# A change to a kernel

A Trainium2 kernel in raw Bass. Each change is traced through the code before it is run; then its result is given, and at the end why.

## The inputs

From the reference program:

~~~python
D_MODEL = 2048
BATCH = 1
SEQ = 1024
DEPTH = 1
DEC_BATCH = 8
DEC_SEQ = 16
PAST_LEN = 512
CHUNK = 64
QBLOCK = 128
D_ATTN = D_MODEL // 2
D_CONV = D_MODEL - D_ATTN
N_HEADS = 8
HEAD_DIM = D_ATTN // N_HEADS
N_KV_HEADS = 2
KV_GROUP = N_HEADS // N_KV_HEADS
KV_DIM = N_KV_HEADS * HEAD_DIM
N_IDX_HEADS = 16
IDX_DIM = 64
TOPK_MAX = 256
CONV_WIDTH = 3
RMS_EPS = 1e-6
SPLIT_SIZES = (D_ATTN, KV_DIM, KV_DIM, D_ATTN, N_IDX_HEADS * IDX_DIM, IDX_DIM, N_IDX_HEADS,
               D_CONV, D_CONV, D_CONV, D_CONV)
D_PROJ = 3 * D_ATTN + 2 * KV_DIM + N_IDX_HEADS * IDX_DIM + IDX_DIM + N_IDX_HEADS + D_CONV * 3
kernel_name = "hybrid_dsa_shortconv_stream_step"
_drawn_inputs = setup_inputs
def setup_inputs(seed: int = 0) -> dict:
    key = jax.random.key(seed)
    ks = jax.random.split(key, 12)
    f32 = jnp.float32
    return {
        "x_prompt": jax.random.normal(ks[0], (BATCH, SEQ, D_MODEL), f32),
        "x_sample": jax.random.normal(ks[1], (DEC_BATCH, DEC_SEQ, D_MODEL), f32),
        "cache_k": jax.random.normal(ks[2], (DEPTH, DEC_BATCH, PAST_LEN, N_KV_HEADS, HEAD_DIM), f32),
        "cache_v": jax.random.normal(ks[3], (DEPTH, DEC_BATCH, PAST_LEN, N_KV_HEADS, HEAD_DIM), f32),
        "cache_idx_k": jax.random.normal(ks[4], (DEPTH, DEC_BATCH, PAST_LEN, IDX_DIM), f32),
        "state_conv": jax.random.normal(ks[5], (DEPTH, DEC_BATCH, CONV_WIDTH - 1, D_CONV), f32),
        "g_pre": 1.0 + 0.05 * jax.random.normal(ks[6], (DEPTH, D_MODEL), f32),
        "w_in": jax.random.normal(ks[7], (DEPTH, D_MODEL, D_PROJ), f32) * D_MODEL ** -0.5,
        "w_conv": jax.random.normal(ks[8], (DEPTH, CONV_WIDTH, D_CONV), f32) * CONV_WIDTH ** -0.5,
        "w_out": jax.random.normal(ks[9], (DEPTH, D_MODEL, D_MODEL), f32) * D_MODEL ** -0.5,
        "g_post": 1.0 + 0.05 * jax.random.normal(ks[10], (DEPTH, D_MODEL), f32),
    }
def setup_inputs(seed=0):
    import zlib
    import numpy as np
    out = dict(_drawn_inputs(seed))
    spreads = {}
    factors = {}
    for name, (base, spread) in spreads.items():
        noise = np.random.default_rng([zlib.crc32(name.encode()), seed]).standard_normal(out[name].shape)
        drawn = base * np.exp(spread * noise) if base else spread * noise
        out[name] = __import__('jax').numpy.asarray(drawn.astype(out[name].dtype))
    for name, factor in factors.items():
        out[name] = (out[name] * factor).astype(out[name].dtype)
    return out
~~~

## The kernel

This version passes the check below. Parts that the changes do not touch are left out, as marked.

~~~python
from contextlib import ExitStack
import concourse.bass as bass
from concourse import mybir
F32 = mybir.dt.float32
F32R = mybir.dt.float32r
BF16 = mybir.dt.bfloat16
ALU = mybir.AluOpType
ACT = mybir.ActivationFunctionType
AX_X = mybir.AxisListType.X
P = 128
D = 2048
KT = D // P
SEQ, NB, NS = 1024, 8, 16
PAST = 512
T_A, T_B = 512 + NB * NS, 512
# ... lines 16 to 19 left out
HD, IH, ID = 128, 16, 64
TOPK = 256
KEYS_S = PAST + NS
HALF_S = KEYS_S // 2
TOPK_S = min(TOPK, KEYS_S // 4)
PAD_S = -TOPK_S % 8
ROUNDS, ROUNDS_S = TOPK // 8, (TOPK_S + PAD_S) // 8
SCALE = HD ** -0.5
EPS = 1e-6
NEG_MASK = -1e30
NEG_LATER = -3.0e38
NEG_TAKEN = -3.4e38
# ... lines 32 to 45 stand in the diff
PHASE_START = (0, NP, OUT_A, OUT_B)
PHASE_LAST = (NP - 1, OUT_A - 1, OUT_B - 1, NT - 1)
SLOTS = 8
PER = KT // SLOTS
# ... lines 50 to 68 left out
    return sum(1 for x in TURN if x < n and TILES[x][1] in kinds and group in (None, TILES[x][0]))
def block_column(b):
    return P * b + (P if b >= 4 else 0)
def group_of(b):
    return "A" if b < 4 else "B"
def pieces(b):
    n = P * (b + 1)
# ... lines 76 to 86 stand in the diff
        out += [(("IKS", b), 2), (("HS", b, 0), 2), (("SEL", b, 0), 0), (("HS", b, 1), 2), (("SEL", b, 1), 0)]
    return out + [(("ISCS",), 1)] + [(("TK", "s", r), 2) for r in range(0, ROUNDS_S, 2)]
def softmax_steps(group, us):
    out = []
    blocks = range(4) if group == "A" else range(4, 8)
    units = [(b, kv) for kv in range(2) for b in blocks]
    for i, (b, kv) in enumerate(units):
        if i == 0:
            out += [(("KK", group, 0), 2), (("QQ", *units[0]), 2)]
        if b == blocks[0]:
            out += [(("VV", group, kv), 1)]
        n = P * (b + 1)
        out += [(("S", b, kv, h), ((n + 60) / 960 + n / 1920 + 0.6) / us) for h in range(4)]
        if i + 1 < len(units):
# ... lines 101 to 107 stand in the diff
def stream_softmax_steps():
    out = [(("QQS",), 1), (("KS", 0), 3)]
# ... lines 110 to 128 stand in the diff
TAIL = SLOTS * NT
SIDE = timetable()
ORDER = [s for slot in sorted(SIDE) for s in SIDE[slot]]
NTH = {}
for _s in ORDER:
    NTH[_s] = sum(1 for x in NTH if x[0] == _s[0])
POSITION = {s: i for i, s in enumerate(ORDER)}
def before(step, kind):
    return sum(1 for s in ORDER[:POSITION[step]] if s[0] == kind)
AHEAD = 10
SLOT_OF = {s: slot for slot in SIDE for s in SIDE[slot]}
LOADING = ("IK", "QI", "QS", "IKS", "KK", "VV", "QQ", "QQS", "KS", "SS", "NX", "FIN")
def released_by(step):
    kind, n = step[0], NTH[step]
    same = [s for s in ORDER if s[0] == kind]
    before_it = ORDER[:POSITION[step]]
    if kind in ("KS", "QI") and n > 0:
        return same[n - 1]
    if kind == "KK" and n > 0:
# ... lines 148 to 159 stand in the diff
        return ("ZS",)
# ... lines 161 to 167 stand in the diff
    group = step[1] if kind in ("IK", "KK", "VV") else group_of(step[1]) if kind in ("QI", "QQ") else "A"
    return SLOTS * (tile_number(group, *source) + 1) + 5
LOADS = {}
# ... lines 171 to 177 stand in the diff
MASKS_A = sum(1 for b in MASKS if b == "s" or b < 4)
UNITS_A = sum(1 for s in ORDER if s[0] == "ZZ" and s[1] < 4)
UNITS = sum(1 for s in ORDER if s[0] == "ZZ")
HEADS_A = 2 * sum(1 for s in ORDER if s[0] == "HEAD" and s[1] < 4)
# ... lines 182 to 184 left out
PT_A = sum(1 for s in ORDER if s[0] == "PT" and s[1] < 4)
UNITS_X = [(i, j) for i in range(5) for j in range(4)] + [(5 + i, j) for j in range(4) for i in range(4)]
NX_A, NX_B = 20, 16
def build(nc, x_prompt, x_sample, cache_k, cache_v, cache_idx_k, state_conv, g_pre, w_in, w_conv, w_out, g_post,
          y_prompt, y_sample, new_k_p, new_v_p, new_ik_p, conv_p, new_k_s, new_v_s, new_ik_s, conv_s):
    def scratch(name, rows, cols=T_ALL, dt=F32):
        return nc.dram_tensor(name, (rows, cols), dt).ap()
# ... lines 192 to 194 left out
    z_og = scratch("z_og", T_A, D)
# ... lines 196 to 198 left out
    xs = x_sample.rearrange("b t d -> (b t) d")
    ys = y_sample.rearrange("b t d -> (b t) d")
    def token_rows(prompt, streams, i):
        if i == 4:
            return streams
        r = P * (i if i < 4 else i - 1)
        return prompt[r:r + P]
    with ExitStack() as ctx:
        def semaphores(names):
            return tuple(ctx.enter_context(nc.semaphore(name)) for name in names.split())
        def semaphore_ring(name, k):
            return [ctx.enter_context(nc.semaphore(f"{name}{i}")) for i in range(k)]
# ... lines 211 to 213 left out
        (sem_x_ssq, sem_x_ms, sem_x_rt, sem_x_rdy, sem_x_read, sem_x_tr, sem_x_hi, sem_x_lo, sem_cs_out, sem_z_hi,
# ... lines 215 to 221 left out
        (sem_kk_ld, sem_kk_hi, sem_kk_lo, sem_vv_ld, sem_vv_hi, sem_vv_lo, sem_qq_hi, sem_qq_lo, sem_s_pe, sem_s_max,
         sem_s_nb, sem_s_exp, sem_s_norm, sem_pt_pe, sem_pt_hi, sem_pt_lo, sem_pv_pe, sem_z_dve) = semaphores(
            "kk_ld kk_hi kk_lo vv_ld vv_hi vv_lo qq_hi qq_lo s_pe s_max s_nb s_exp s_norm pt_pe pt_hi pt_lo pv_pe "
            "z_dve")
        (sem_z_out, sem_qqs_ld, sem_ks_tr, sem_ks_cp, sem_ss_pe, sem_ss_max, sem_ss_nb, sem_ss_exp, sem_ss_norm,
         sem_ps_tr, sem_ps_cp, sem_pvs_pe, sem_vs_dve, sem_zs_out) = semaphores(
            "z_out qqs_ld ks_tr ks_cp ss_pe ss_max ss_nb ss_exp ss_norm ps_tr ps_cp pvs_pe vs_dve zs_out")
        (sem_o_ms, sem_o_rt, sem_o_rs, sem_fin, sem_fin_out, sem_dve_chain, sem_pool_chain) = semaphores(
            "o_ms o_rt o_rs fin fin_out dve_chain pool_chain")
        sem_w_ld = semaphore_ring("w_ld", RING)
        sem_evac = semaphore_ring("evac", 2)
        sem_ev_rdy = semaphore_ring("ev_rdy", 2)
        sem_ev_out = semaphore_ring("ev_out", 2)
        sem_nat_out = semaphore_ring("nat_out", 2)
        sem_x_ld = semaphore_ring("x_ld", 4)
        sem_z_ld = semaphore_ring("z_ld", 4)
        sem_qq_ld = semaphore_ring("qq_ld", 2)
        sem_iks_ld = semaphore_ring("iks_ld", 2)
        sem_ksk_ld = semaphore_ring("ksk_ld", 2)
        sem_ksv_ld = semaphore_ring("ksv_ld", 1)
        sem_ksm_ld = semaphore_ring("ksm_ld", 2)
        sem_fx_ld = semaphore_ring("fx_ld", 2)
        def sb(name, shape, dt=F32, stack=ctx):
            return stack.enter_context(nc.sbuf_tensor(name, shape, dt))
        act_hi = sb("act_hi", [P, KT, T_A], F32R)
        act_lo = sb("act_lo", [P, KT, T_A], F32R)
        w_raw = sb("w_raw", [P, RING, KT // 2, P])
# ... lines 249 to 266 left out
        cs = sb("cs", [P, 8, 2 + 2 * NB])
# ... lines 268 to 275 left out
        o_stat = [stat[:, 24 + 5 * i:29 + 5 * i] for i in range(4)]
        attention = ExitStack()
        F = sb("F", [P, 4096], F32, attention)
        raw = sb("raw", [P, 1024], F32, attention)
        qraw = sb("qraw", [P, 1024], F32, attention)
        keys_hi = sb("keys_hi", [P, 1024], F32R, attention)
        keys_lo = sb("keys_lo", [P, 1024], F32R, attention)
# ... lines 283 to 291 left out
        sga = sb("sga", [P, 2, 512], F32, attention)
        zat = sb("zat", [P, 512], F32, attention)
        xh = [(F[:, 0:1024], F[:, 1024:2048]), (F[:, 2048:3072], F[:, 3072:4096]),
              (conv[:, 0:1024], conv[:, 1024:2048]), (raw[:], qraw[:])]
        qs_v = F[0:ID, 0:2048].rearrange("p (b h q) -> p b h q", b=NB, h=IH)
# ... lines 297 to 306 stand in the diff
        p_all = F[:, :].rearrange("p (h s) -> p h s", h=4)
        attention.close()
        o_nat = sb("o_nat", [P, 4, D])
        fin_o = sb("fin_o", [P, 2, D])
        fin_x = sb("fin_x", [P, 2, D])
        ps = ctx.enter_context(nc.psum_tensor("ps", [P, 8, 512], F32))
        block = ctx.enter_context(nc.Block())
        def tile_view(n):
            a = 2 * (n % 2)
            if TILES[n][0] == "A":
                return ps[:, a:a + 2, 0:T_A // 2], lambda t: t[:, 0:T_A].rearrange("p (a n) -> p a n", a=2)
            return ps[:, a, 0:T_B], lambda t: t[:, 0:T_B]
# ... lines 319 to 324 stand in the diff
        @block.sync
        def _(sp):
            def spilled(group, kind, index):
                done = EV_SPILLS[tile_number(group, kind, index)]
                sp.wait_ge(sem_ev_out[0], 16 * done[0])
                sp.wait_ge(sem_ev_out[1], 16 * done[1])
            def load_weights(h):
                if h < 2 * NT:
                    sp.wait_ge(sem_w_lo, max(h - RING + 1, 0))
                    _, kind, _, col = TILES[h // 2]
                    src = (w_out_v if kind == "o" else w_in_v)[:, KT // 2 * (h % 2):KT // 2 * (h % 2 + 1), col:col + P]
                    sp.dma_start(w_raw[:, h % RING], src).then_inc(sem_w_ld[h % RING], 16)
            def load_x(i):
                buf = xh[i % 5 % 4] if i < 5 else xh[i - 5]
                slot = i % 5 % 4 if i < 5 else i - 5
                if i == 4:
                    sp.wait_ge(sem_x_read, 1)
                if i in (5, 6):
                    sp.wait_ge(sem_sel_pe, 2 * NB)
# ... lines 344 to 349 left out
                for c in range(2):
                    sp.dma_start(buf[c], rows[:, 1024 * c:1024 * (c + 1)]).then_inc(sem_x_ld[slot], 16)
# ... lines 352 to 363 left out
            def spill(n):
                group, kind, index, _ = TILES[n]
# ... lines 366 to 388 left out
            def index_loads(step):
# ... lines 390 to 402 left out
                elif kind == "QI":
# ... lines 404 to 411 left out
                    src = z_qi[:, block_column(b):block_column(b) + P].rearrange("(h d) t -> d h t", d=ID)
# ... lines 413 to 415 left out
                elif kind == "QS":
# ... lines 417 to 422 left out
                    for j in range(2):
                        for h in range(8):
                            row = ID + 8 * j + h
                            src = z_kiwi[row:row + 1, 512:T_A].rearrange("o (b q) -> (o q) b", q=NS)
# ... lines 427 to 429 left out
                elif kind == "IKS":
                    b = step[1]
                    sp.wait_ge(sem_x_read, 5)
# ... lines 433 to 435 left out
            def softmax_loads(step):
                kind, n = step[0], NTH[step]
                if kind == "KK":
                    _, group, kv = step
                    spilled(group, "k", 1)
                    sp.wait_ge(sem_vv_lo, n)
                    sp.wait_ge(sem_ik_lo, 1 if group == "A" else 2)
                    sp.wait_ge(sem_x_read, 9)
                    for c, src in enumerate(key_columns(z_k[P * kv:P * kv + P], group)):
                        sp.dma_start(raw[:, 512 * c:512 * c + 512], src).then_inc(sem_kk_ld, 16)
                elif kind == "VV":
                    _, group, kv = step
# ... lines 448 to 450 left out
                    sp.dma_start(raw[:, 0:P * nt].rearrange("p (t d) -> p t d", t=nt),
                                 new_v_p[0, 0][0:P * nt, kv].rearrange("(t p) d -> p t d", p=P)
                                 ).then_inc(sem_vv_ld, 16)
# ... lines 454 to 460 stand in the diff
                    sp.wait_ge(sem_qq_lo, max(n - 1, 0))
                    sp.wait_ge(sem_z_dve, max(n - 1, 0))
# ... lines 463 to 468 stand in the diff
                    sp.dma_start(sga[:, u].rearrange("p (h t) -> p h t", h=4),
                                 z_ga[512 * kv:512 * kv + 512, c:c + P].rearrange("(h d) t -> d h t", d=P)
                                 ).then_inc(sem_qq_ld[u], 16)
                    sp.dma_start(msk[:, u, 0:w], z_mask[P * b:P * b + P, 0:w]).then_inc(sem_qq_ld[u], 16)
                elif kind == "QQS":
                    sp.wait_ge(sem_qq_lo, UNITS_A)
                    sp.wait_ge(sem_vv_lo, 2)
                    for b in range(NB):
                        c = 512 + NS * b
                        sp.dma_start(qraw[:, P * b:P * b + P].rearrange("p (h q) -> p h q", h=8),
                                     z_q[:, c:c + NS].rearrange("(h d) q -> d h q", d=P)).then_inc(sem_qqs_ld, 16)
                    sp.dma_start(z_s, z_ga[:, 512:T_A].rearrange("(h d) t -> d h t", d=P)).then_inc(sem_qqs_ld, 16)
# ... lines 481 to 487 stand in the diff
                    sp.wait_ge(sem_s_max, 4 * UNITS_A)
                    sp.wait_ge(sem_ss_max, max(b - 1, 0))
                    for h in range(8):
                        sp.dma_start(msk[NS * h:NS * h + NS, b % 2, 0:KEYS_S],
                                     z_mask[8 * P + NS * b:8 * P + NS * (b + 1), 0:KEYS_S]
                                     ).then_inc(sem_ksm_ld[b % 2], 16)
# ... lines 494 to 502 stand in the diff
                if kind == "CHUNKS" or (kind == "TK" and last_rounds(step)):
                    b = step[1]
                    m = MASKS.index(b)
                    w, r = (KEYS_S, 8 * P) if b == "s" else (P * (b + 1), P * b)
                    sp.wait_ge(sem_mask, m + 1)
                    sp.dma_start(z_mask[r:r + P, 0:w], msk[:, 0, 0:w]).then_inc(sem_mask_out, 16)
                elif kind == "ZZ":
                    _, b, kv = step
                    c = block_column(b)
                    sp.wait_ge(sem_z_dve, n + 1)
                    sp.dma_start(z_mix[512 * kv:512 * kv + 512, c:c + P].rearrange("(h d) t -> d h t", d=P),
                                 zat[:].rearrange("p (h t) -> p h t", h=4)).then_inc(sem_z_out, 16)
                elif kind == "ZS":
                    sp.wait_ge(sem_vs_dve, NB)
# ... lines 517 to 535 stand in the diff
                load_x(i)
            load_weights(0)
            load_weights(1)
            load_x(4)
            load_weights(2)
            for j in range(3):
                sp.dma_start(wcv[:, j], w_conv[0, j].rearrange("(c p) -> p c", p=P),
                             allow_slow_non_contiguous=True).then_inc(sem_wcv_ld, 16)
            for c in range(8):
                sp.dma_start(st[:, c], state_conv[0][:, :, P * c:P * (c + 1)].rearrange("b j p -> p (b j)"),
                             allow_slow_non_contiguous=True).then_inc(sem_st_ld, 16)
            for slot in range(TAIL + 1):
# ... lines 548 to 565 left out
                if n and s == 2 and TILES[n - 1][1] in SPILLED:
                    spill(n - 1)
                if n and s == 4 and TILES[n - 1][1] in TURNED:
                    store_turned(n - 1)
# ... lines 570 to 591 stand in the diff
            sp.wait_ge(sem_z_out, 16 * UNITS)
            sp.wait_ge(sem_zs_out, 16)
            spilled("B", "ga", 7)
# ... lines 595 to 619 left out
        def _(pe):
            def transpose(out, in_):
                return nc.tensor.transpose(out, in_, ident[0:in_.shape[0], 0:in_.shape[0]])
            def norm_unit(m):
# ... lines 624 to 631 left out
                for r in range(4):
                    c = P * (4 * (j % 2) + r)
                    last = transpose(ps[:, 4 + m % 4, P * r:P * r + P], half[:, c:c + P])
# ... lines 635 to 671 left out
            def score_product(b, bank, operands):
                k, c = pieces(b)
                for x in range(k):
                    for i, (lhs, rhs) in enumerate(operands):
                        last = nc.tensor.matmul(ps[:, bank + x, 0:c], lhs, rhs[:, c * x:c * (x + 1)],
                                                start=(i == 0), stop=(i == len(operands) - 1))
                return last
            def index_step(step):
# ... lines 680 to 682 left out
                    pe.wait_ge(sem_ik_lo, NTH["IK", group_of(b)] + 1)
                    pe.wait_ge(sem_qi_lo, NTH["QI", b, hp // 4] + 1)
# ... lines 685 to 693 left out
                elif kind == "IKS":
# ... lines 695 to 698 left out
                    for t in range(4):
                        last = transpose(ps[0:ID, 4, P * t:P * t + P], iknat[:, b % 2, t])
                    last.then_inc(sem_iks_tr, 1)
                elif kind == "HS":
# ... lines 703 to 706 left out
                    for x in range(2):
                        lhs = qs_v[:, b, 8 * j:8 * j + 8].rearrange("p h q -> p (h q)")
                        last = nc.tensor.matmul(ps[:, 4 + x, 0:HALF_S], lhs, ikt[:, HALF_S * x:HALF_S * (x + 1)],
                                                start=True, stop=True)
                    last.then_inc(sem_hs_pe, 1)
                elif kind == "SEL":
                    _, b, j = step
                    pe.wait_ge(sem_hs_r, n + 1)
                    for x in range(2):
                        last = nc.tensor.matmul(ps[:, 6 + x, 0:HALF_S], sel[:, 112 - NS * b:112 - NS * b + P],
                                                r_s[:, HALF_S * x:HALF_S * (x + 1)], start=(n == 0), stop=(n == 2 * NB - 1))
                    last.then_inc(sem_sel_pe, 1)
            def value_product(p, j, count):
                pe.wait_ge(sem_pt_lo, p + 1)
                for i, (lhs, rhs) in enumerate(((v_hi, pt_hi), (v_hi, pt_lo), (v_lo, pt_hi))):
                    last = nc.tensor.matmul(ps[:, 4, :], lhs[:, P * j:P * j + P], rhs[:, p % 2],
                                            start=(j == 0 and i == 0), stop=(j == count - 1 and i == 2))
                last.then_inc(sem_pv_pe, 1)
            def softmax_step(step):
                kind, n = step[0], NTH[step]
                if kind == "S":
                    _, b, kv, h = step
# ... lines 729 to 742 stand in the diff
                    pe.wait_ge(sem_s_norm, 4 * (u + 1))
                    pe.wait_ge(sem_vv_lo, NTH["VV", group_of(b), kv] + 1)
                    pe.wait_ge(sem_pt_lo, max(n - 1, 0))
                    for h in range(4):
                        last = transpose(ps[:, 6 + n % 2, P * h:P * h + P], p_all[:, h, P * j:P * j + P])
                    last.then_inc(sem_pt_pe, 1)
# ... lines 749 to 753 left out
                elif kind == "KS":
                    b = step[1]
                    pe.wait_ge(sem_ksk_ld[b % 2], 16 * (b // 2 + 1))
                    pe.wait_ge(sem_z_dve, UNITS_A)
                    pe.wait_ge(sem_ps_cp, max(b - 1, 0))
                    for kv in range(2):
                        for t in range(4):
                            last = transpose(ps[:, 4 + kv, P * t:P * t + P], knat[:, t, P * kv:P * kv + P])
                    last.then_inc(sem_ks_tr, 1)
                elif kind == "SS":
                    b = step[1]
                    pe.wait_ge(sem_ks_cp, b + 1)
                    pe.wait_ge(sem_qqs_ld, 16 * (NB + 2))
                    pe.wait_ge(sem_vs_dve, b)
                    pe.wait_ge(sem_pt_lo, PT_A)
                    for kv in range(2):
                        for x in range(2):
                            last = nc.tensor.matmul(ps[64 * kv:64 * kv + 64, 6 + x, 0:HALF_S],
                                                    qraw[:, P * b + 64 * kv:P * b + 64 * kv + 64],
                                                    kts[:, kv, HALF_S * x:HALF_S * (x + 1)], start=True, stop=True)
                    last.then_inc(sem_ss_pe, 1)
                elif kind == "PS":
                    b = step[1]
                    pe.wait_ge(sem_ss_norm, b + 1)
                    pe.wait_ge(sem_ks_cp, min(b + 2, NB))
                    for t in range(4):
                        transpose(ps[:, 4, P * t:P * t + P], p_s[:, P * t:P * t + P])
                    transpose(ps[0:NS, 5, 0:P], p_s[:, PAST:KEYS_S]).then_inc(sem_ps_tr, 1)
                elif kind == "VS":
                    b = step[1]
                    pe.wait_ge(sem_ps_cp, b + 1)
                    pe.wait_ge(sem_ksv_ld[0], 32 * (b + 1))
                    pe.wait_ge(sem_ss_max, b + 1)
# ... lines 787 to 793 stand in the diff
            for m in range(NX_A):
                norm_unit(m)
            for slot in range(TAIL):
                n, s = divmod(slot, SLOTS)
# ... lines 798 to 808 left out
        def _(act):
# ... lines 810 to 816 left out
            def squares(i):
                slot = i % 5 % 4 if i < 5 else i - 5
                act.wait_ge(sem_x_ld[slot], 32 * (1 + (i >= 4) + (i >= 5 and slot == 0)))
# ... lines 820 to 889 left out
                    act.wait_ge(sem_ik_ld, 32 if step[1] == "A" else 96)
# ... lines 891 to 895 left out
                    act.wait_ge(sem_head_pe, 2 * before(step, "HEAD"))
# ... lines 897 to 912 left out
            def softmax_step(step):
                kind, n = step[0], NTH[step]
                if kind == "KK":
                    w = 512 if step[1] == "A" else 1024
                    act.wait_ge(sem_kk_ld, (16, 32, 64, 96)[n])
                    act.wait_ge(sem_s_pe, 16 * n)
                    act.wait_ge(sem_head_pe, HEADS_A if n < 2 else HEADS)
                    copy(keys_hi[:, 0:w], raw[:, 0:w]).then_inc(sem_kk_hi, 1)
                elif kind == "VV":
                    w = 512 if step[1] == "A" else 1024
                    act.wait_ge(sem_vv_ld, 16 * (n + 1))
                    act.wait_ge(sem_pv_pe, before(step, "PT"))
                    act.wait_ge(sem_head_pe, HEADS_A if n < 2 else HEADS)
                    copy(v_hi[:, 0:w], raw[:, 0:w]).then_inc(sem_vv_hi, 1)
                elif kind == "QQ":
                    u = n % 2
                    act.wait_ge(sem_qq_ld[u], 48 * (n // 2 + 1))
                    act.wait_ge(sem_s_pe, 4 * max(n - 1, 0))
                    copy(q_hi[:, u], qraw[:, 512 * u:512 * u + 512]).then_inc(sem_qq_hi, 1)
                elif kind == "S":
                    _, b, kv, h = step
# ... lines 934 to 937 left out
                elif kind == "PT":
                    act.wait_ge(sem_pt_pe, n + 1)
                    act.wait_ge(sem_pv_pe, max(n - 1, 0))
                    copy(pt_hi[:, n % 2], ps[:, 6 + n % 2]).then_inc(sem_pt_hi, 1)
# ... lines 942 to 947 stand in the diff
                    copy(kts[:, :, PAST:KEYS_S], k_new[:, :, NS * b:NS * (b + 1)])
                    copy(kts[:, :, 0:PAST], ps[:, 4:6]).then_inc(sem_ks_cp, 1)
                elif kind == "SS":
# ... lines 951 to 953 left out
                elif kind == "PS":
                    act.wait_ge(sem_ps_tr, n + 1)
                    act.wait_ge(sem_pvs_pe, n)
                    copy(pts[:, 0:4], ps[:, 4].rearrange("p (t n) -> p t n", t=4))
                    copy(pts[0:NS, 4], ps[0:NS, 5, 0:P]).then_inc(sem_ps_cp, 1)
            def root_step(step):
                if step[0] == "RMS":
                    n = NTH[step]
                    act.wait_ge(sem_o_ms, n + 1)
                    nc.scalar.activation(o_stat[2], o_stat[1], ACT.Sqrt).then_inc(sem_o_rt, 1)
# ... lines 964 to 995 left out
        def _(dve):
# ... lines 997 to 1079 left out
                dve.wait_ge(sem_gb_silu, c + 8 * (group == "B") + 1)
# ... lines 1081 to 1094 left out
                    dve.wait_ge(sem_nat_out[1], 16 * turned_before(n, "A", TURNED[:3]))
# ... lines 1096 to 1115 left out
            def index_step(step):
# ... lines 1117 to 1147 left out
                        dve.wait_ge(sem_isum, 2 * before(step, "HEAD"))
# ... lines 1149 to 1169 left out
                elif kind == "ISCS":
                    dve.wait_ge(sem_sel_pe, 2 * NB)
# ... lines 1172 to 1174 left out
            def divide(b, h, n):
# ... lines 1176 to 1178 left out
                nc.vector.tensor_scalar(p, p, rs[:, h:h + 1], None, ALU.mult).then_inc(sem_s_norm, 1)
            def softmax_step(step):
                kind, n = step[0], NTH[step]
                if kind == "KK":
                    w = 512 if step[1] == "A" else 1024
                    dve.wait_ge(sem_kk_hi, n + 1)
                    low(keys_lo[:, 0:w], raw[:, 0:w], keys_hi[:, 0:w]).then_inc(sem_kk_lo, 1)
# ... lines 1186 to 1193 left out
                elif kind == "S":
                    _, b, kv, h = step
                    dve.wait_ge(sem_s_pe, n + 1)
                    if h == 0:
# ... lines 1198 to 1204 stand in the diff
                    dve.wait_ge(sem_s_max, n + 1)
                    nc.vector.tensor_scalar(nb_[:, h:h + 1], mx[:, h:h + 1], -SCALE, None, ALU.mult
                                            ).then_inc(sem_s_nb, 1)
                    if h > 0:
                        divide(b, h - 1, n - 1)
                elif kind == "NRM":
                    _, b, kv = step
                    divide(b, 3, NTH["S", b, kv, 3])
                elif kind == "PT":
                    dve.wait_ge(sem_pt_hi, n + 1)
                    low(pt_lo[:, n % 2], ps[:, 6 + n % 2], pt_hi[:, n % 2]).then_inc(sem_pt_lo, 1)
                elif kind == "ZZ":
                    dve.wait_ge(sem_pv_pe, before(step, "PT"))
                    dve.wait_ge(sem_z_out, 16 * n)
                    nc.vector.tensor_tensor(zat[:], ps[:, 4], sga[:, n % 2], ALU.mult).then_inc(sem_z_dve, 1)
                elif kind == "SS":
# ... lines 1221 to 1224 left out
                    dve.wait_ge(sem_pt_pe, PT_A)
# ... lines 1226 to 1230 left out
                    nc.vector.tensor_scalar(nb_s, mx_s, -SCALE, None, ALU.mult).then_inc(sem_ss_nb, 1)
                    dve.wait_ge(sem_ss_exp, n + 1)
                    link(nc.vector.reciprocal(rs_s, sm_s))
                    nc.vector.tensor_scalar(p_s, p_s, rs_s, None, ALU.mult).then_inc(sem_ss_norm, 1)
                elif kind == "VS":
                    b = step[1]
                    dve.wait_ge(sem_pvs_pe, b + 1)
                    g = z_s[:, :, NS * b:NS * b + NS]
                    nc.vector.tensor_tensor(g, ps[:, 6, 0:P].rearrange("p (h q) -> p h q", h=8), g, ALU.mult
                                            ).then_inc(sem_vs_dve, 1)
            def final_step(step):
                kind, n = step[0], NTH[step]
# ... lines 1243 to 1249 stand in the diff
                    link(inverse_root(o_stat))
                elif kind == "FIN":
# ... lines 1252 to 1259 stand in the diff
                    normalise_x(i)
                if i > 0:
                    for m in range(4 * (i - 1), 4 * i):
                        unit_low(m)
            for slot in range(TAIL + SLOTS):
# ... lines 1265 to 1280 left out
                if slot < TAIL:
                    for step in SIDE.get(slot, ()):
                        index_step(step)
                        softmax_step(step)
                        final_step(step)
                        if step[0] == "NX":
                            normalise_x(step[1])
            for step in SIDE[TAIL]:
                final_step(step)
FIN_LOADS = [16 * sum(2 if j < 5 else 1 for j in range(i % 2, i + 1, 2)) for i in range(9)]
_INS = ["x_prompt", "x_sample", "cache_k", "cache_v", "cache_idx_k", "state_conv", "g_pre", "w_in", "w_conv",
        "w_out", "g_post"]
_OUTS = [(1, 1024, 2048), (8, 16, 2048), (1, 1, 1024, 2, 128), (1, 1, 1024, 2, 128), (1, 1, 1024, 64),
         (1, 1, 2, 1024), (1, 8, 16, 2, 128), (1, 8, 16, 2, 128), (1, 8, 16, 64), (1, 8, 2, 1024)]
def kernel(**inputs):
# ... lines 1296 to 1300 left out
    for name in _INS:
        a = np.ascontiguousarray(inputs[name])
        arrays["in_" + name] = a
        args.append(nc.dram_tensor("in_" + name, a.shape, mybir.dt.from_np(a.dtype), kind="ExternalInput").ap())
    for i, shape in enumerate(_OUTS):
        args.append(nc.dram_tensor(f"out_{i}", shape, F32, kind="ExternalOutput").ap())
# ... lines 1307 to 1309 left out
~~~

## The check

Each version is built for the chip and then run in the instruction-level simulator with its race detector on. The run must end, and the outputs must be finite and agree with the reference within bounds. A version can fail by a data race, a semaphore race, a deadlock, NaN or inf, wrong values, a read of memory that it has not written, or a refusal by the build. The simulator fills memory that was never written with NaN and refuses most reads of bytes that still belong to an earlier tile. The race detector takes semaphore waits and drains, with what follows from them, as order. Queue order serves between TensorE's matmuls and transposes, except in the row-tile case below; on another engine it does not order a compute instruction's write after an earlier compute instruction's read, whatever the distance. It also counts as data races, when nothing orders them, two engines on one PSUM bank and 32-partition quadrant, reads included; two matmuls from different row tiles of one tiling mode into one bank and quadrant; and two Pool instructions in which different Q7 cores both read or both write the same 16 partitions, the cores being counted from each operand's start partition. A wait on an engine's compute instruction covers its earlier compute instructions. Most reads of SBUF or PSUM bytes last written under another tensor's name are refused, padding included.

## Change 1, to the kernel above

~~~diff
--- before.py
+++ after.py
@@ -32,14 +32,15 @@
 NEG_CUT = -3.3e38
 Q0, K0, V0, GA0, QI0, KI0 = 0, 1024, 1280, 1536, 2560, 3584
 BG0, CG0, HC0, GB0 = 3664, 4688, 5712, 6736
-PROJ = ([("kiwi", 0, KI0)] + [("k", i, K0 + P * i) for i in range(2)] + [("v", i, V0 + P * i) for i in range(2)]
-        + [("qi", i, QI0 + P * i) for i in range(8)] + [("q", i, Q0 + P * i) for i in range(8)]
-        + [t for c in range(8) for t in (("cg", c, CG0 + P * c), ("hc", c, HC0 + P * c),
-                                         ("bg", c, BG0 + P * c), ("gb", c, GB0 + P * c))]
-        + [("ga", i, GA0 + P * i) for i in range(8)])
+_FIRST = ([("kiwi", 0, KI0)] + [("k", i, K0 + P * i) for i in range(2)] + [("v", i, V0 + P * i) for i in range(2)]
+          + [("qi", i, QI0 + P * i) for i in range(8)] + [("q", i, Q0 + P * i) for i in range(8)])
+_CONV = [t for c in range(8) for t in (("cg", c, CG0 + P * c), ("hc", c, HC0 + P * c),
+                                       ("bg", c, BG0 + P * c), ("gb", c, GB0 + P * c))]
+_GATE = [("ga", i, GA0 + P * i) for i in range(8)]
+PROJ = {"A": _FIRST + _CONV + _GATE, "B": _FIRST + _GATE[:6] + _CONV + _GATE[6:]}
 OUTP = [("o", i, P * i) for i in range(KT)]
-NP, NO = len(PROJ), len(OUTP)
-TILES = ([("A", *t) for t in PROJ] + [("B", *t) for t in PROJ]
+NP, NO = len(PROJ["A"]), len(OUTP)
+TILES = ([("A", *t) for t in PROJ["A"]] + [("B", *t) for t in PROJ["B"]]
          + [("A", *t) for t in OUTP] + [("B", *t) for t in OUTP])
 NT = len(TILES)
 OUT_A, OUT_B = 2 * NP, 2 * NP + NO
@@ -76,11 +77,14 @@
     k = 1 if n <= 512 else 2
     return k, n // k
 US_A, US_B = 1.63, 1.30
+TKF, FA, FB, FS = 1.1, 1.0, 1.2, 1.0
 def index_steps(b, us):
     n = P * (b + 1)
-    out = [(("QI", b, 0), 1), (("QI", b, 1), 1)]
-    out += [(("HEAD", b, hp), (2 * (n + 60) / 960 * 1.15 + 0.3) / us) for hp in range(IH // 2)]
-    return out + [(("TK", b, r), 2 * 2 * (n + 60) / 960 * 1.12 / us) for r in range(0, ROUNDS, 2)]
+    out = [(("QI", b, 0), 1)]
+    for hp in range(IH // 2):
+        out += [(("HEAD", b, hp), (2 * (n + 60) / 960 * 1.15 + 0.3) / us)] + ([(("QI", b, 1), 0)] if hp == 2 else [])
+    out[-1] = (out[-1][0], out[-1][1] + 2 / us)
+    return out + [(("TK", b, r), TKF * 2 * 2 * (n + 190) / 960 / us) for r in range(0, ROUNDS, 2)]
 def stream_index_steps():
     out = [(("QS",), 2)]
     for b in range(NB):
@@ -101,7 +105,7 @@
             if b == blocks[-1]:
                 out += [(("KK", group, 1), 0)]
             out += [(("QQ", *units[i + 1]), 0)]
-        out += [(("NRM", b, kv), 1.5 / us)]
+        out += [(("NRM", b, kv), (1 + n / 1000) / us)]
         out += [(("PT", b, kv, j), 1.4 / us) for j in range(b + 1)]
         out += [(("ZZ", b, kv), 1.5 / us)]
     return out
@@ -110,19 +114,25 @@
     for b in range(NB):
         out += [(("SS", b), 2)] + ([(("KS", b + 1), 2)] if b + 1 < NB else []) + [(("PS", b), 1.5), (("VS", b), 1)]
     return out + [(("ZS",), 1)]
+PLACED = [0]
 def timetable():
     side = {}
     def place(steps, tile, end):
         at = float(SLOTS * tile)
+        at = max(at, float(PLACED[0]))
         for step, width in steps:
             side.setdefault(min(int(at), SLOTS * end - 1), []).append(step)
             at += width
+        PLACED[0] = at
     place([(("CHUNKS", 0), 1), (("CHUNKS", 1), 1), (("IK", "A"), 2)]
           + index_steps(2, US_A) + index_steps(3, US_A) + stream_index_steps(), 22, NP - 7)
     place([(("NX", i), 8) for i in range(5, 9)], NP - 6, NP - 1)
-    place(softmax_steps("A", US_B) + stream_softmax_steps(), NP + 1, NP + 21)
-    place([(("IK", "B"), 2)] + [s for b in range(4, 8) for s in index_steps(b, US_B)], NP + 21, 2 * NP)
-    place(softmax_steps("B", US_A), 2 * NP + 1, OUT_B - 1)
+    softmax_b = softmax_steps("B", US_A)
+    cut = [s[0] for s in softmax_b].index(("ZZ", 7, 0)) + 1
+    early = [s for s in softmax_b[:cut] if s[0] not in (("KK", "B", 1), ("QQ", 4, 1))]
+    place([(s, FA * w) for s, w in softmax_steps("A", US_B)] + [(s, FS * w) for s, w in stream_softmax_steps()], NP + 1.5, NP + 22)
+    place([(("IK", "B"), 3)] + [s for b in range(4, 8) for s in index_steps(b, US_B)] + [(s, w * FB) for s, w in early], NP + 17, 2 * NP+2)
+    place([(("KK", "B", 1), 2), (("QQ", 4, 1), 2)] + [(s, w * FB) for s, w in softmax_b[cut:]], 2 * NP + 1.7, OUT_B - 1)
     place([(("RMS", "A"), 3)] + [(("FIN", i), 16) for i in range(5)], OUT_B + 1, OUT_B + 14)
     side[TAIL] = [("RMS", "B")] + [("FIN", i) for i in range(5, 9)]
     return side
@@ -148,12 +158,13 @@
         return [s for s in ORDER if s[0] == "VV"][n - 1]
     if kind == "VV":
         return [s for s in ORDER if s[0] == "KK"][n]
-    if kind == "QQ" and n > 1:
-        return [s for s in ORDER if s[0] == "ZZ"][n - 2]
+    if kind == "QQ":
+        return max([s for s in before_it if s[0] == "TK"][-1:] + [s for s in ORDER if s[0] == "ZZ"][max(n - 2, 0):max(n - 1, 0)],
+                   key=POSITION.get)
     if kind in ("IKS", "FIN") and n > 1:
         return same[n - 2]
-    if kind == "SS" and n > 0:
-        return [s for s in before_it if s[0] == "VS"][-1]
+    if kind == "SS":
+        return [s for s in before_it if s[0] in ("VS", "ZZ")][-1]
     if kind == "QQS":
         return [s for s in before_it if s[0] in ("QQ", "VV")][-1]
     if step == ("IK", "B"):
@@ -161,7 +172,7 @@
     return None
 def spilled_at(step):
     kind = step[0]
-    source = {"IK": ("kiwi", 0), "QI": ("qi", 7), "QS": ("qi", 7), "KK": ("k", 1), "VV": ("v", 1), "QQ": ("ga", 7),
+    source = {"IK": ("kiwi", 0), "QI": ("qi", 7), "QS": ("qi", 7), "KK": ("k", 1), "VV": ("v", 1), "QQ": ("ga", 3 + 4 * (step[-1] == 1)),
               "QQS": ("ga", 7), "FIN": ("o", KT - 1)}.get(kind)
     if source is None:
         return 0
@@ -171,7 +182,8 @@
 for _s in ORDER:
     if _s[0] in LOADING and SLOT_OF[_s] < TAIL:
         _free = released_by(_s)
-        LOADS.setdefault(max(SLOT_OF[_s] - AHEAD, SLOT_OF[_free] if _free else 0, spilled_at(_s)), []).append(_s)
+        LOADS.setdefault(max(SLOT_OF[_s] - AHEAD, SLOT_OF[_free] + (_free[0] in ("TK", "ZS")) if _free else 0, spilled_at(_s)),
+                         []).append(_s)
 def last_rounds(step):
     return step[2] + 2 >= (ROUNDS_S if step[1] == "s" else ROUNDS)
 MASKS = [s[1] for s in ORDER if s[0] == "CHUNKS" or (s[0] == "TK" and last_rounds(s))]
@@ -297,10 +309,10 @@
         iknat = F[:, 2048:2560].rearrange("p (s t d) -> p s t d", s=2, t=4)
         ikt, r_s = F[0:ID, 2560:2560 + KEYS_S], F[:, 3088:3088 + KEYS_S]
         ik_new = F[0:ID, 3616:3616 + P]
-        knat = F[:, 0:1024].rearrange("p (t e) -> p t e", t=4)
-        kts = F[:, 1024:1024 + 2 * KEYS_S].rearrange("p (k s) -> p k s", k=2)
-        vs = F[:, 2080:2080 + 1280].rearrange("p (t e) -> p t e", t=5)
-        p_s = F[:, 3360:3360 + KEYS_S]
+        knat = F[:, :].rearrange("p (t x) -> p t x", t=4)[:, :, 512:768]
+        kts = F[:, 768:768 + 2048].rearrange("p (k x) -> p k x", k=2)[:, :, 0:KEYS_S]
+        p_s, vs_new = F[:, 2816:2816 + KEYS_S], F[0:NS, 3840:4096]
+        vs = sga[:].rearrange("p u (t e) -> p (u t) e", t=2)
         pts = isc[:, 0:640].rearrange("p (t n) -> p t n", t=5)
         k_new = isc[:, 640:896].rearrange("p (k t) -> p k t", k=2)
         z_s = raw[:].rearrange("p (h t) -> p h t", h=8)
@@ -319,6 +331,8 @@
         def score_view(bank, b):
             k, c = pieces(b)
             return ps[:, bank:bank + k, 0:c], lambda t: t[:, 0:k * c].rearrange("p (a n) -> p a n", a=k)
+        def residual(i):
+            return (fin_x if i < 7 else fin_o)[:, i % 2]
         def ev_free(e):
             old = EV_TILE[e - 2]
             return 16 * EV_SPILLS[old][e % 2], turned_before(old + 1)
@@ -454,7 +468,7 @@
                 elif kind == "QQ":
                     _, b, kv = step
                     u, c, w = n % 2, block_column(b), P * (b + 1)
-                    spilled(group_of(b), "ga", 7)
+                    spilled(group_of(b), "ga", 3 + 4 * kv)
                     sp.wait_ge(sem_mask_out, 16 * (MASKS_A if b < 4 else len(MASKS)))
                     sp.wait_ge(sem_qi_lo, QI_A if b < 4 else QI_ALL)
                     sp.wait_ge(sem_x_read, 9)
@@ -463,6 +477,7 @@
                     sp.wait_ge(sem_s_max, 4 * max(n - 1, 0))
                     if n >= UNITS_A:
                         sp.wait_ge(sem_ss_max, NB)
+                        sp.wait_ge(sem_pvs_pe, NB)
                     sp.dma_start(qraw[:, 512 * u:512 * u + 512].rearrange("p (h t) -> p h t", h=4),
                                  z_q[512 * kv:512 * kv + 512, c:c + P].rearrange("(h d) t -> d h t", d=P)
                                  ).then_inc(sem_qq_ld[u], 16)
@@ -481,7 +496,7 @@
                     sp.dma_start(k_new, z_k[:, 512:T_A].rearrange("(k d) t -> d k t", d=P)).then_inc(sem_qqs_ld, 16)
                 elif kind == "KS":
                     b = step[1]
-                    sp.wait_ge(sem_pt_pe, PT_A)
+                    sp.wait_ge(sem_x_read, 9)
                     sp.wait_ge(sem_ks_tr, b)
                     sp.dma_start(knat, cache_k[0, b].rearrange("(t p) k d -> p t (k d)", p=P)
                                  ).then_inc(sem_ksk_ld[b % 2], 16)
@@ -494,9 +509,11 @@
                 elif kind == "SS":
                     b = step[1]
                     sp.wait_ge(sem_pvs_pe, b)
+                    sp.wait_ge(sem_z_dve, UNITS_A)
+                    sp.wait_ge(sem_pt_pe, PT_A)
                     sp.dma_start(vs[:, 0:4], cache_v[0, b].rearrange("(t p) k d -> p t (k d)", p=P)
                                  ).then_inc(sem_ksv_ld[0], 16)
-                    sp.dma_start(vs[0:NS, 4], new_v_s[0, b].rearrange("t k d -> t (k d)")
+                    sp.dma_start(vs_new, new_v_s[0, b].rearrange("t k d -> t (k d)")
                                  ).then_inc(sem_ksv_ld[0], 16)
             def stores(step):
                 kind, n = step[0], NTH[step]
@@ -517,19 +534,21 @@
                     sp.dma_start(z_mix[0:1024, 512:T_A].rearrange("(h d) t -> d h t", d=P), z_s
                                  ).then_inc(sem_zs_out, 16)
                 elif kind == "FIN":
-                    sp.wait_ge(sem_fin, n + 1)
                     i = step[1]
                     src = fin_o[:, i % 2] if i < 5 else o_nat[:, i - 5]
-                    sp.dma_start(token_rows(y_prompt[0], ys, i), src).then_inc(sem_fin_out, 16)
+                    for c in range(2):
+                        cut = slice(D // 2 * c, D // 2 * (c + 1))
+                        sp.wait_ge(sem_fin, 2 * n + c + 1)
+                        sp.dma_start(token_rows(y_prompt[0], ys, i)[:, cut], src[:, cut]).then_inc(sem_fin_out, 16)
             def load_final(i):
                 sp.wait_ge(sem_z_out, 16 * UNITS)
                 sp.wait_ge(sem_z_lo, 2 * KT)
-                sp.wait_ge(sem_fin, max(i - 1, 0))
+                sp.wait_ge(sem_fin, 2 * min(max(i - 1, 0), 5))
+                sp.wait_ge(sem_fin_out, 32 * (max(i - 1, 0) if i < 5 else i - 3 if i > 6 else 0))
                 if i < 5:
                     sp.wait_ge(sem_nat_out[0], 16 * turned_before(OUT_B))
-                    sp.wait_ge(sem_fin_out, 16 * max(i - 1, 0))
                     sp.dma_start(fin_o[:, i % 2], z_og[P * i:P * (i + 1)]).then_inc(sem_fx_ld[i % 2], 16)
-                sp.dma_start(fin_x[:, i % 2], token_rows(x_prompt[0], xs, i)).then_inc(sem_fx_ld[i % 2], 16)
+                sp.dma_start(residual(i), token_rows(x_prompt[0], xs, i)).then_inc(sem_fx_ld[i % 2], 16)
             load_x(0)
             sp.dma_start(gbc[:], g_pre[0:1, :].broadcast_to([P, D])).then_inc(sem_g_ld, 16)
             for i in range(1, 4):
@@ -570,22 +589,21 @@
                 if slot == SLOTS * NP + 16:
                     sp.wait_ge(sem_x_rdy, 9)
                     sp.dma_start(gbc[:], g_post[0:1, :].broadcast_to([P, D])).then_inc(sem_g_ld, 16)
+                if slot == SLOTS * (OUT_A + 2):
+                    sp.wait_ge(sem_hc_rdy, 16)
+                    for c in range(8):
+                        part = slice(P * c, P * c + P)
+                        sp.dma_start(conv_p[0, 0][:, part].rearrange("j p -> p j"), cs[:, c, 0:2],
+                                     allow_slow_non_contiguous=True).then_inc(sem_cs_out, 16)
+                        sp.dma_start(conv_s[0][:, :, part].rearrange("b j p -> p (b j)"), cs[:, c, 2:2 + 2 * NB],
+                                     allow_slow_non_contiguous=True).then_inc(sem_cs_out, 16)
                 if slot == SLOTS * (NT - 1):
-                    load_final(5)
-                    load_final(6)
+                    for i in range(5, 9):
+                        load_final(i)
             for step in SIDE[TAIL]:
                 stores(step)
-                if step in (("FIN", 5), ("FIN", 6)):
-                    load_final(step[1] + 2)
-            sp.wait_ge(sem_hc_rdy, 16)
-            for c in range(8):
-                part = slice(P * c, P * c + P)
-                sp.dma_start(conv_p[0, 0][:, part].rearrange("j p -> p j"), cs[:, c, 0:2],
-                             allow_slow_non_contiguous=True).then_inc(sem_cs_out, 16)
-                sp.dma_start(conv_s[0][:, :, part].rearrange("b j p -> p (b j)"), cs[:, c, 2:2 + 2 * NB],
-                             allow_slow_non_contiguous=True).then_inc(sem_cs_out, 16)
             sp.wait_ge(sem_cs_out, 16 * 16)
-            sp.wait_ge(sem_fin_out, 16 * 9)
+            sp.wait_ge(sem_fin_out, 32 * 9)
             sp.wait_ge(sem_nat_out[0], 16 * turned_before(OUT_B))
             sp.wait_ge(sem_nat_out[1], 16 * turned_before(NP))
             sp.wait_ge(sem_mask_out, 16 * len(MASKS))
@@ -729,14 +747,15 @@
                     u = NTH["QQ", b, kv]
                     pe.wait_ge(sem_qq_lo, u + 1)
                     pe.wait_ge(sem_kk_lo, NTH["KK", group_of(b), kv] + 1)
-                    pe.wait_ge(sem_s_max, n)
+                    pe.wait_ge(sem_s_max, max(n - 1, 0))
                     pe.wait_ge(sem_z_dve, u)
+                    pe.wait_ge(sem_pt_lo, before(step, "PT"))
                     if n == 0:
                         pe.wait_ge(sem_x_lo, NX_A + NX_B)
                     if n == 4 * UNITS_A:
                         pe.wait_ge(sem_isum, HEADS)
                     hi, lo = q_hi[:, u % 2, P * h:P * h + P], q_lo[:, u % 2, P * h:P * h + P]
-                    score_product(b, 4, ((hi, keys_hi), (hi, keys_lo), (lo, keys_hi))).then_inc(sem_s_pe, 1)
+                    score_product(b, 4 + 2 * (h % 2), ((hi, keys_hi), (hi, keys_lo), (lo, keys_hi))).then_inc(sem_s_pe, 1)
                 elif kind == "PT":
                     _, b, kv, j = step
                     u = NTH["QQ", b, kv]
@@ -787,7 +806,8 @@
                     for kv in range(2):
                         for t in range(5):
                             r = P if t < 4 else NS
-                            last = nc.tensor.matmul(ps[:, 6, 64 * kv:64 * kv + 64], vs[0:r, t, P * kv:P * kv + P],
+                            v = (vs[:, t] if t < 4 else vs_new)[:, P * kv:P * kv + P]
+                            last = nc.tensor.matmul(ps[:, 6, 64 * kv:64 * kv + 64], v,
                                                     pts[0:r, t, 64 * kv:64 * kv + 64], start=(t == 0), stop=(t == 4))
                     last.then_inc(sem_pvs_pe, 1)
             pe.wait_ge(sem_const, 1)
@@ -942,6 +962,7 @@
                 elif kind == "KS":
                     b = step[1]
                     act.wait_ge(sem_ks_tr, b + 1)
+                    act.wait_ge(sem_pt_pe, PT_A)
                     act.wait_ge(sem_ss_pe, b)
                     if b == 0:
                         act.wait_ge(sem_qqs_ld, 16 * (NB + 2))
@@ -1198,7 +1219,7 @@
                         dve.wait_ge(sem_pt_pe, before(step, "PT"))
                         dve.wait_ge(sem_x_read, 9)
                         dve.wait_ge(sem_pvs_pe, before(step, "VS"))
-                    v, like = score_view(4, b)
+                    v, like = score_view(4 + 2 * (h % 2), b)
                     nc.vector.tensor_tensor_reduce(out=like(p_all[:, h]), in0=v, in1=like(msk[:, NTH["QQ", b, kv] % 2]),
                                                    scale=1.0, scalar=-3.0e38, op0=ALU.add, op1=ALU.max,
                                                    accum_out=mx[:, h:h + 1]).then_inc(sem_s_max, 1)
@@ -1243,7 +1264,7 @@
                 if kind == "RMS":
                     k = TT[step[1]]
                     dve.wait_ge(sem_nat_sq, KT * (n + 1))
-                    dve.wait_ge(sem_fin, 5 * n)
+                    dve.wait_ge(sem_fin, 10 * n)
                     link(nc.vector.tensor_reduce(o_stat[0][:, 0:k], o_ssq[:, 0:k, :], AX_X, ALU.add))
                     nc.vector.tensor_scalar(o_stat[1], o_stat[0], 1.0 / D, EPS, ALU.mult, ALU.add).then_inc(sem_o_ms, 1)
                     dve.wait_ge(sem_o_rt, n + 1)
@@ -1252,8 +1273,11 @@
                     i = step[1]
                     dve.wait_ge(sem_fx_ld[i % 2], FIN_LOADS[i])
                     o, r = (fin_o[:, i % 2], i) if i < 5 else (o_nat[:, i - 5], i - 5)
-                    nc.vector.scalar_tensor_tensor(out=o, in0=o, scalar=o_stat[3][:, r:r + 1], in1=fin_x[:, i % 2],
-                                                   op0=ALU.mult, op1=ALU.add).then_inc(sem_fin, 1)
+                    for c in range(2):
+                        cut = slice(D // 2 * c, D // 2 * (c + 1))
+                        nc.vector.scalar_tensor_tensor(out=o[:, cut], in0=o[:, cut], scalar=o_stat[3][:, r:r + 1],
+                                                       in1=residual(i)[:, cut], op0=ALU.mult, op1=ALU.add
+                                                       ).then_inc(sem_fin, 1)
             nc.vector.memset(o_stat[0], 0.0)
             for i in range(6):
                 if i < 5:
~~~

### Trace

1. Hunks in order.
 - Tile list: B takes ga 0..5 before the convolution tiles, ga 6,7 last. NP stays 61, NT 154.
 - index_steps: QI(b,1) moves behind HEAD(b,2).
 - timetable: PLACED carries the end forward; group B's kv 0 softmax moves ahead of the output phase.
 - released_by, spilled_at, LOADS: new slots.
 - Views: knat, kts, p_s, vs_new in F; vs in sga.
 - residual(i); loads and stores of QQ, KS, SS, FIN; load_final.
 - State stores move to slot 992; load_final(5..8) all at slot 1224.
 - PE: S banks 4/5 or 6/7 by h; V from vs_new. ACT: extra wait in KS. DVE: same bank choice, FIN in halves.

2. Tile order. B holds 21 first tiles, 6 gates, 32 convolution tiles, 2 gates: 61, with every (kind, index) once. QQ kv 0 reads z_ga rows 0..511, ga 0..3; kv 1 reads 512..1023, ga 4..7. `spilled(group_of(b), "ga", 3 + 4 * kv)` names the last gate of each. q precedes ga in both lists, so z_q is covered. ga 7 stays last in B, so the final `spilled("B", "ga", 7)` keeps its reach. The evacuation lines are left out.

3. Step order. Can two placements interleave? `at = max(at, float(PLACED[0]))` keeps each later placement at or above the earlier unclamped end, and the clamps rise. Softmax A starts at 8*62.5 = 500; with the streams it ends near 633. Index B takes about 306, ending near 939. Early softmax B adds about 65, reaching about 1004; steps past 991 share slot 991 in append order. The remainder starts near 1004 and ends near 1070, before 1096. Order holds.

4. The cut. The generator gives S(7,0,*), KK(B,1), QQ(4,1), NRM, PT, ZZ(7,0), then VV(B,1). The filter takes out KK and QQ and the last placement puts them in front of VV. Every step occurs once, and QQ numbering is unchanged. KK n=3: ACT waits s_pe 48, twelve units of four heads, all placed before.

5. QI(b,1). Heads 0..3 need QI 0, heads 4..7 need QI 1 (`NTH["QI", b, hp // 4] + 1`); it stands after head 2, before head 4. Counts such as `2 * before(step, "HEAD")` are recomputed from ORDER. Part of the QI load is left out.

6. Score banks. S n waits `sem_s_max, max(n - 1, 0)`: S 5 (h=1, banks 6/7) needs 4 reads, S 0..3; its earlier user of those banks is S 3. S 4 needs 3, S 0..2; its even-bank predecessor is S 2. PT's banks 6/7 are free through `pe.wait_ge(sem_pt_lo, before(step, "PT"))`: pt_lo follows pt_hi, so ACT and DVE have both read. Bank 4 of the value product is free through `sem_z_dve, u`. In the other direction, PT waits s_norm 4(u+1), behind all four s_max reads. The first B score waits isum HEADS; the first A score waits x_lo 36. DVE's `score_view(4 + 2 * (h % 2), b)` matches PE.

7. Does the new pt_lo wait close a cycle? The last PT's pt_hi needs `sem_pv_pe, max(n - 1, 0)`, products PE has issued earlier. DVE's PT steps come before the next S. No cycle.

8. F layout, columns. knat: 512-768, 1536-1792, 2560-2816, 3584-3840. kts: 768-1296, 1792-2320. p_s: 2816-3344. vs_new: 3840-4096. None overlap. Group A's p_all occupies 0-512 of each 1024 block, so knat may land while PTs run. kts hits head 1 at 1024-1296 and head 2 at 2048-2320, but ACT now waits `sem_pt_pe, PT_A`. p_s hits head 3 at 3072-3344; DVE's SS waits pt_pe PT_A.

9. knat against earlier F users: KS waits x_read 9. The x loads into F for tiles 5 and 6 waited sel_pe 16, so the index views are behind them. x_read also guards other reuse of these x buffers (load_x(4), IKS). Later p_all writes of B wait `sem_pvs_pe, before(step, "VS")` = 8, behind the KS, SS and PS reads on PE.

10. vs in sga: [P,2,512] becomes [P,4,256], 4 KiB either way. SS 0 waits z_dve 8, so every A gate is read. B's QQ gate load adds `sem_pvs_pe, NB`. SS b waits pvs_pe b, so the single buffer is not overwritten. vs_new has 16 rows from partition 0, matching pts[0:NS, 4]; both tensors are fp32 in SBUF.

11. Can SP block ahead of its own stores? SS is released by ZZ(3,1); its z_dve 8 needs z_out 16*7, and the store of ZZ number 6 was issued earlier. QQ(4,0) waits for all mask stores; its load is at last TK slot + 1. KS 0 sits about two S steps before the last S of A; its s_max 32 needs ZZ stores already issued. QQ n=0 and n=1 have empty ZZ slices but a TK, so `max` is not empty.

12. FIN counts. Two increments per step: load 2 needs sem_fin 2 and fin_out 32, load 4 needs 6 and 96. Load 7 targets fin_o[:, 1], last used by FIN 3: fin_out 32*4 = 128. Load 8 targets fin_o[:, 0], last used by FIN 4: 160. Loads 5 and 6 target fin_x, last read by FIN 3 and 4: sem_fin 8 and 10. RMS B waits 10. All five A stores precede slot 1224, so nothing hangs. End: 32*9, matching 18 DMAs.

13. Semaphore mixing. Loads 5 and 7 are now both in flight on fx_ld[1]. The ring stands at 64; FIN 5 waits 80 and either load can supply engine increments. The Trainium skill warns about two DMAs sharing a semaphore. Loads 6 and 8 do the same on ring 0 (112 of 128). This is a real question on hardware. Does the check report it? The version above already issues the stores of FIN 0 and 1 (slots 1115, 1131) before load 2 (slot 1137) waits fin_out 16, provided stores run near their own slot. The +1 for TK supports a lag of at most one, since QQ's mask wait would otherwise stop SP before the store. That version passes with same-queue DMAs of one shape, which argues against a report here, but does not prove it. The loop lines are left out.

14. Does FIN i read the right residual? 5 and 6 use fin_x, 7 and 8 fin_o, in both the load and the DVE line, via `residual(i)`. The halves are disjoint, in place, and each store waits 2n+c+1.

15. State stores at slot 992 wait hc_rdy 16, the same guard as before. The last B hc is tile 117, earlier than slot 992, so the wait ends.

16. Output phase. The z loads at the phase boundary are left out; softmax B now runs beside them. What staging they use cannot be seen, so no fault is drawn from it.

17. Weighing. Bank sharing, F overlays, counts and queue order all close on printed lines. Left open is the fx_ld sharing of step 13, which comes late and resembles a pattern already accepted. The riskiest new access is the score in banks 6/7, closed by `pe.wait_ge(sem_pt_lo, before(step, "PT"))`. The forecast is a pass, with a semaphore race as the main alternative.

Verdict before the run: it passes the check (chance of passing: 71 in 100).

### Result

The version failed with a semaphore race.

~~~text
SemaphoreRace: DVE (I-22773) waits for semaphore $212 fx_ld1 >= 80, which can be met by SP (I-1619) (incremented it to 80) and also by SP (I-1629) (incremented it to 96): on hardware the wait may pass after either.
~~~

## Trying a fix

Step 13 found this. DVE's FIN 5 waits `sem_fx_ld[1]` at 80; load 5 takes it to 80, load 7, issued beside it, to 96. Load 8 repeats this against 112. Each later load needs ordering behind counted increments.

~~~diff
--- before.py
+++ after.py
@@ -545,5 +545,7 @@
                 sp.wait_ge(sem_z_lo, 2 * KT)
                 sp.wait_ge(sem_fin, 2 * min(max(i - 1, 0), 5))
-                sp.wait_ge(sem_fin_out, 32 * (max(i - 1, 0) if i < 5 else i - 3 if i > 6 else 0))
+                sp.wait_ge(sem_fin_out, 32 * (max(i - 1, 0) if i < 5 else 5 if i > 6 else 0))
+                if i > 6:
+                    sp.wait_ge(sem_fx_ld[i % 2], FIN_LOADS[i - 2])
                 if i < 5:
                     sp.wait_ge(sem_nat_out[0], 16 * turned_before(OUT_B))
~~~

SP now waits for 80 before load 7 and 112 before load 8, so their increments follow those FIN 5 and FIN 6 count. Both loads wait for 160 on the store semaphore, the whole total before the tail stores, which load 8 already demanded; no cycle appears. The separate residual buffers and early loads stay. The remaining risk is the store waits of loads 2 to 4, whose order rests on left-out loop lines, or a hidden second fault. Chance of passing: 84 in 100.

The patched version passed the check.

The run confirms the `fx_ld` waits before loads 7 and 8, though not on a chip. They cure the fault and give up overlap of load 7 with 5 and 8 with 6. "Each later load needs ordering behind counted increments" is too narrow: order after DVE's wait also serves. The printed report does not name the 128 wait. Whether the store waits of loads 2 to 4 are ordered rests on left-out lines.

## Why change 1 failed

On a semaphore that only DMAs raise, an increment that a wait does not count is safe only when ordered after the wait or after the counted increments. The Trainium skill's page on DMA bandwidth and descriptors gives the ground: a later DMA's engines can fill an earlier count. On a chip FIN 5 could read residual bytes that have not landed, so this is real harm. Before the change, loads 7 and 8 followed the stores of FIN 5 and 6.

The trace in hindsight. Step 13 found the pair, then set it aside: "That version passes with same-queue DMAs of one shape, which argues against a report here". The precedent concerned another semaphore, `sem_fin_out`, and rested on an assumed store slot. Loads 5 and 7 are themselves same-queue DMAs of one shape, and that did not protect them.

The diff showed the lost protection. The removed lines issued load 7 after `stores(("FIN", 5))`, whose `sp.wait_ge(sem_fin, n + 1)` follows DVE's wait. The new wait is capped by `min(max(i - 1, 0), 5)`, below FIN 5. Step 12 counted these waits only for buffer reuse, and step 17 called the pattern already accepted. Step 17's claim that the counts close is false for `sem_fx_ld`. The fin_out waits of loads 2 to 4 stay in the patched version; its pass speaks for their order, but the loop lines that set it are left out.

To carry over. When a change issues DMA loads earlier on a shared semaphore, check for each load that some wait still places it after the consumer's wait for the previous count, or after the increments which that wait counts; a free destination buffer or the same issuing queue does not supply that order.
